# A change to a kernel

A Trainium2 kernel in raw Bass. Each change is traced through the code before it is run; then its result is given, and at the end why.

## The inputs

From the reference program:

~~~python
D_MODEL = 1024
BATCH = 1
SEQ = 512
DEPTH = 2
N_A = DEPTH // 2
N_B = DEPTH - N_A
POOL_WINDOWS = (2, 4, 8, 16)
N_GROUPS = len(POOL_WINDOWS)
GROUP_DIM = D_MODEL // N_GROUPS
N_HEADS = 8
HEAD_DIM = D_MODEL // (2 * N_HEADS)
V_DIM = 2 * HEAD_DIM
QK_WIDTH = N_HEADS * 2 * HEAD_DIM
V_WIDTH = N_HEADS * V_DIM
D_FF = 4 * D_MODEL
N_BUCKETS = 32
MAX_DISTANCE = 128
Q_BLOCK = 128
EPS = 1e-6
kernel_name = "yoco_pool_diffattn_hybrid"
_drawn_inputs = setup_inputs
def setup_inputs(seed: int = 0) -> dict:
    key = jax.random.key(seed)
    ks = jax.random.split(key, 24)
    f = jnp.float32
    nrm = lambda k, shape, sc: jax.random.normal(k, shape, f) * sc
    return {
        "x": nrm(ks[0], (BATCH, SEQ, D_MODEL), 1.0),
        "norm_mix": 1.0 + nrm(ks[1], (DEPTH, D_MODEL), 0.05),
        "norm_mlp": 1.0 + nrm(ks[2], (DEPTH, D_MODEL), 0.05),
        "pool_w": nrm(ks[3], (N_A, N_GROUPS, GROUP_DIM, GROUP_DIM), GROUP_DIM ** -0.5),
        "pool_scale": 1.0 + nrm(ks[4], (N_A, D_MODEL), 0.05),
        "kv_norm": 1.0 + nrm(ks[5], (D_MODEL,), 0.05),
        "w_kv": nrm(ks[6], (D_MODEL, QK_WIDTH + V_WIDTH), D_MODEL ** -0.5),
        "k_norm": 1.0 + nrm(ks[7], (HEAD_DIM,), 0.05),
        "rel_bias": nrm(ks[8], (N_BUCKETS, N_HEADS), 0.5),
        "w_q": nrm(ks[9], (N_B, D_MODEL, QK_WIDTH), D_MODEL ** -0.5),
        "q_norm": 1.0 + nrm(ks[10], (N_B, HEAD_DIM), 0.05),
        "lam_q1": nrm(ks[11], (N_B, HEAD_DIM), 0.1),
        "lam_k1": nrm(ks[12], (N_B, HEAD_DIM), 0.1),
        "lam_q2": nrm(ks[13], (N_B, HEAD_DIM), 0.1),
        "lam_k2": nrm(ks[14], (N_B, HEAD_DIM), 0.1),
        "subln": 1.0 + nrm(ks[15], (N_B, V_DIM), 0.05),
        "w_o": nrm(ks[16], (N_B, V_WIDTH, D_MODEL), V_WIDTH ** -0.5),
        "w_mlp_in": nrm(ks[17], (DEPTH, D_MODEL, D_FF), D_MODEL ** -0.5),
        "w_mlp_out": nrm(ks[18], (DEPTH, D_FF, D_MODEL), D_FF ** -0.5),
    }
def setup_inputs(seed=0):
    import zlib
    import numpy as np
    out = dict(_drawn_inputs(seed))
    spreads = {}
    factors = {'k_norm': 5.429,
     'q_norm': 5.02,
     'lam_k1': 3.189,
     'lam_q2': 3.628,
     'lam_k2': 5.322,
     'subln': 3.271}
    for name, (base, spread) in spreads.items():
        noise = np.random.default_rng([zlib.crc32(name.encode()), seed]).standard_normal(out[name].shape)
        drawn = base * np.exp(spread * noise) if base else spread * noise
        out[name] = __import__('jax').numpy.asarray(drawn.astype(out[name].dtype))
    for name, factor in factors.items():
        out[name] = (out[name] * factor).astype(out[name].dtype)
    return out
~~~

## The kernel

This version passes the check below. Parts that the changes do not touch are left out, as marked.

~~~python
import math
import numpy as np
import concourse.bass as bass
from concourse import mybir
from contextlib import ExitStack
D = 1024
S = 512
P = 128
KC = D // P
TT = S // P
WINDOWS = (2, 4, 8, 16)
G = len(WINDOWS)
# ... lines 13 to 23 left out
UNIT = 2048
# ... lines 25 to 31 left out
NQ, NPAIR, TH = 4, 4, S // 2
A11, A12, A22, S3, S1, S2, S4, A21 = range(8)
N_OP = 7
P1, P5, P2, P6, P3, P7, P4 = range(7)
OPERAND = (A11, S1, A12, S2, S4, S3, A22)
OUT_RAW = (1, 0, 3, 0, 2, 1, 0)
N_IN = NQ * NPAIR
def u_in(l, n):
    return U_MLP[l] + n + 7 * max(0, (n - 1) // NPAIR)
def u_out(l, q, p):
    return U_MLP[l] + min(NPAIR * q + 5, N_IN) + 7 * q + p
# ... lines 43 to 62 left out
def build_program(nc, x, norm_mix, norm_mlp, pool_w, pool_scale, kv_norm, w_kv, k_norm, rel_bias,
# ... lines 64 to 68 left out
    with ctx:
        def sb(name, shape, dt=F32):
            return ctx.enter_context(nc.sbuf_tensor(name, shape, dt))
        def sem(name):
            return ctx.enter_context(nc.semaphore(name))
        xT = sb("xT", [P, KC, S])
        raw = [sb(f"raw{i}", [P, UNIT]) for i in range(2)]
        w_high_buf = [sb(f"w_high{i}", [P, UNIT], F32R) for i in range(2)]
        w_low_buf = [sb(f"w_low{i}", [P, UNIT], F32R) for i in range(2)]
# ... lines 78 to 121 left out
        relu_buf = [region(i * S, S) for i in range(2)]
        pre = [region(at, 8 * TH).rearrange("p (s n) -> p s n", n=TH) for at in (1024, 4096)]
        ring = [region(2048 + i * S, S) for i in range(2)]
        ssum = region(3072, S)
        rexp = region(4096, S)
        kv_sq = region(6400, KC * S).rearrange("p (c t) -> p c t", c=KC)
        out_sb = region(6400, TT * D).rearrange("p (i d) -> p i d", i=TT)
        mlp_raw = [[raw[0][:, :], raw[1][:, :], region(6400, UNIT), region(6400 + UNIT, UNIT)],
                   [raw[0][:, :], raw[1][:, :]] + [xT[:, 4 * i:4 * i + 4, :].rearrange("p k n -> p (k n)") for i in range(2)]]
        a_high_flat = a_high_buf[:, :, :].rearrange("p k n -> p (k n)")
        a_low_flat = a_low_buf[:, :, :].rearrange("p k n -> p (k n)")
        def operand(flat, n, first, last=None):
            at = (n % NPAIR) * N_OP * TH
            return flat[:, at + first * TH:at + (first + 1 if last is None else last) * TH]
        x_tok = region(0, TT * D).rearrange("p (i d) -> p i d", i=TT)
        h_tok = region(4096, TT * D).rearrange("p (i d) -> p i d", i=TT)
        band_sb = region(8192, 2 * G * BAND).rearrange("p (f g n) -> p f g n", f=2, g=G)
        param_rows = region(9344, P)
        bucket_sb = region(9472, S)
        bias_rows = region(9984, REL)
        lam_sb = region(10624, 4 * HD).rearrange("p (v d) -> p v d", v=4)
        lam_junk = region(10880, HD)
        P1_AT = [0, 128, 384, 768]
        def p1(i):
            return p1_all[:, P1_AT[i]:P1_AT[i] + P * (i + 1)]
        m_high_buf, m_low_buf = a_high_buf[:, KC:2 * KC, :], a_low_buf[:, KC:2 * KC, :]
        ACT_CHUNKS, DVE_CHUNKS = (4, 5, 6, 7, 0), (1, 2, 3)
        k_hi, k_lo = a_high_buf[:, 8, :], a_low_buf[:, 8, :]
        q_hi, q_lo = a_high_buf[:, 9, :], a_low_buf[:, 9, :]
        v_hi, v_lo = a_high_buf[:, 11, :], a_low_buf[:, 11, :]
        def w_o_high(k):
            return a_high_buf[:, (10, 15)[k] if k < 2 else k, :]
        def w_o_low(k):
            return a_low_buf[:, (10, 15)[k] if k < 2 else k, :]
        AT_PLACE = [(0, 0), (1, 0), (2, 0), (1, 384)]
        AT_COLS = [512, 512, 256]
        bank = [ctx.enter_context(nc.psum_tensor(f"bank{i}", [P, S], F32)) for i in range(8)]
        O, I = bank[0:4], bank[4:8]
        tail_bank = (O[3], I[0])
        scratch_rows = nc.dram_tensor("bias_rows_by_distance", (H, REL), F32, kind="Internal").ap()
        scratch = nc.dram_tensor("bias_by_distance", (H, P, REL), F32, kind="Internal").ap()
        x_landed = [sem(f"x_landed{i}") for i in range(TT)]
        bands_landed = sem("bands_landed")
        params_landed = sem("params_landed")
        gains_landed = sem("gains_landed")
        lam_landed = sem("lam_landed")
        bias_in_landed = sem("bias_in_landed")
        w_landed = [sem(f"w_landed{i}") for i in range(4)]
        t1_landed = sem("t1_landed")
        t3_landed = sem("t3_landed")
        t4_landed = sem("t4_landed")
        bias_stored = sem("bias_stored")
        bias_spread = sem("bias_spread")
        t_landed = sem("t_landed")
        out_stored = sem("out_stored")
        w_high = sem("w_high")
        w_low = sem("w_low")
        pool_half_high = sem("pool_half_high")
        pool_half_low = sem("pool_half_low")
        mixed_high = sem("mixed_high")
        mixed_low = sem("mixed_low")
# ... lines 183 to 188 stand in the diff
        pool_low = sem("pool_low")
        w_used = sem("w_used")
        consts_ready = sem("consts_ready")
        zeros_ready = sem("zeros_ready")
        const_steps = sem("const_steps")
        params_turned = sem("params_turned")
        params_ready = sem("params_ready")
        bias_done = sem("bias_done")
        bias_rows_ready = sem("bias_rows_ready")
        tok_sq = sem("tok_sq")
        tok_last_sq = sem("tok_last_sq")
        tok_rooted = sem("tok_rooted")
        tok_inverse = sem("tok_inverse")
        h_tok_ready = sem("h_tok_ready")
        xt_done = sem("xt_done")
        xt_copied = sem("xt_copied")
        mix_done = sem("mix_done")
        pool_done = sem("pool_done")
        lam_dot = sem("lam_dot")
        lam_exp = sem("lam_exp")
        lam_ready = sem("lam_ready")
        x_ready = sem("x_ready")
        h_high = sem("h_high")
        h_low = sem("h_low")
        norm_sq = sem("norm_sq")
        norm_sum = sem("norm_sum")
        norm_stat = sem("norm_stat")
        norm_reduced = sem("norm_reduced")
        norm_rooted = sem("norm_rooted")
        norm_inverse = sem("norm_inverse")
        norm_spread = sem("norm_spread")
        norm_turned = sem("norm_turned")
        rstd_ready = sem("rstd_ready")
        in_first = sem("in_first")
        z_taken = sem("z_taken")
# ... lines 224 to 227 left out
        tile_done = sem("tile_done")
        tile_taken = sem("tile_taken")
# ... lines 230 to 273 left out
        o_inverse = sem("o_inverse")
        o_spread = sem("o_spread")
        o_turned = sem("o_turned")
        o_ready = sem("o_ready")
        y_turned = sem("y_turned")
        y_copied = [sem(f"y_copied{i}") for i in range(2)]
        X_POOL = len(DVE_CHUNKS)
        X_WO = X_POOL + 8
        H_MLP, H_K, H_Q, H_O = (0, 32), 8, 16, 24
        NORM_MLP, NORM_KV = (0, 2), 1
        KV_ORDER = (4, 5, 6, 7, 0, 1, 2, 3)
        WARM_UP = 8
        POOL_UNITS = [1] + [U_HEAD + 2 + 2 * h for h in range(H)]
        landed, loads = {U_POOL: 16}, [16, 0, 0, 0]
        def count_load(key, slot, n=1):
            loads[slot] += 16 * n
            landed[key] = loads[slot]
        for l in range(2):
            for n in range(5):
                count_load(u_in(l, n), in_raw(n))
            for q in range(NQ):
                if q:
                    for n in range(4 * q + 1, min(4 * q + 5, N_IN)):
                        count_load(u_in(l, n), in_raw(n))
                count_load((l, q, "t1"), 0)
                count_load(u_out(l, q, P1), 1)
                count_load(u_out(l, q, P2), 3)
                count_load(u_out(l, q, P3), 2)
                count_load((l, q, "t3"), 1)
            if l == 0:
                HEAD_LOADS = loads[0] + 16, loads[1] + 32
                loads[0] += 16 * H
                loads[1] += 32 * H
                for u in range(U_WO, U_WO + 4):
                    count_load(u, u % 2, 2 if u == U_WO else 1)
        def kq_landed(n):
# ... lines 310 to 316 stand in the diff
            return 17 * l + n + 1
        pool_v = pool_w[0].rearrange("g (k p) n -> p g k n", p=P)
        wk_v = w_kv.rearrange("(k p) n -> p k n", p=P)
        wq_v = w_q[0].rearrange("(k p) n -> p k n", p=P)
        wo_v = w_o[0].rearrange("(k p) n -> p k n", p=P)
        win_v = [w_mlp_in[l].rearrange("(k p) n -> p k n", p=P) for l in range(2)]
        wout_v = [w_mlp_out[l].rearrange("(q k r p) n -> p q r k n", q=NQ, r=2, p=P) for l in range(2)]
        def w_out_block(l, q, row, col):
            return wout_v[l][:, q, row, :, col * S:(col + 1) * S]
        def tile3(t, k):
            return t[:, :].rearrange("p (k n) -> p k n", k=k)
        block = ctx.enter_context(nc.Block())
        @block.sync
        def _(sp):
            for i in range(TT):
                sp.dma_start(x_tok[:, i, :], x[0, i * P:(i + 1) * P, :]).then_inc(x_landed[i], 16)
            sp.dma_start(band_sb, bands).then_inc(bands_landed, 16)
            sp.dma_start(raw[0][:, :].rearrange("p (g k n) -> p g k n", g=G, k=GD // P), pool_v).then_inc(w_landed[0], 16)
            sp.dma_start(tile3(raw[1], KC), win_v[0][:, :, 0:2 * P]).then_inc(w_landed[1], 16)
            sp.dma_start(bucket_sb[0:NB, :], bucket_rows).then_inc(bias_in_landed, 16)
            sp.dma_start(rel_sb[:, :], rel_bias).then_inc(bias_in_landed, 16)
            for v, lam in enumerate((lam_q1, lam_k1, lam_q2, lam_k2)):
                sp.dma_start(lam_sb[:, v, :], lam[0:1, :].to_broadcast([P, HD])).then_inc(lam_landed, 16)
            def slot_free(u):
                sp.wait_ge(w_low, u - 1)
            def load_in(l, n):
                r = in_raw(n)
                sp.dma_start(tile3(mlp_raw[l][r], KC), win_v[l][:, :, 2 * P * n:2 * P * (n + 1)]).then_inc(w_landed[r], 16)
            def load_out(l, q, row, col, r):
                sp.dma_start(tile3(mlp_raw[l][r], NPAIR), w_out_block(l, q, row, col)).then_inc(w_landed[r], 16)
            def load_mlp(l):
                if l == 1:
                    slot_free(u_in(l, 0))
                    load_in(l, 0)
                slot_free(u_in(l, 1))
# ... lines 352 to 355 left out
                for q in range(NQ):
                    if q:
                        sp.wait_ge(w_low, u_out(l, q - 1, P3) + 1)
                        load_in(l, 4 * q + 1)
                        sp.wait_ge(w_low, u_out(l, q - 1, P7) + 1)
                        load_in(l, 4 * q + 2)
                        sp.wait_ge(w_low, u_out(l, q - 1, P2) + 1)
                        load_in(l, 4 * q + 3)
                        sp.wait_ge(w_low, u_out(l, q - 1, P4) + 1)
# ... lines 365 to 367 left out
                    if 0 < q < NQ - 1:
# ... lines 369 to 382 left out
                    if 0 < q < NQ - 1:
                        sp.wait_ge(w_low, u_in(l, 4 * q + 4) + 1)
                    load_out(l, q, 1, 1, 2)
                    sp.wait_ge(w_low, u_out(l, q, P1) + 1)
# ... lines 387 to 406 left out
            for p, half, f in ((P2, 0, 0), (P3, 0, 1), (P7, 1, 1), (P4, 1, 0)):
                for t in range(2):
                    i = 2 * half + t
                    if p == P4 and t == 1:
                        sp.wait_ge(tail_taken, 1)
                        sp.dma_start(out[0, i * P:(i + 1) * P, 0:TH], out_sb[:, i, 0:TH]).then_inc(out_stored, 16)
                        sp.wait_ge(tile_taken, taken(1, NQ - 1, p, t))
                        sp.dma_start(out[0, i * P:(i + 1) * P, TH:S], out_sb[:, i, TH:S]).then_inc(out_stored, 16)
                        continue
                    sp.wait_ge(tile_taken, taken(1, NQ - 1, p, t))
                    sp.dma_start(out[0, i * P:(i + 1) * P, f * S:(f + 1) * S], out_sb[:, i, f * S:(f + 1) * S])\
# ... lines 418 to 420 left out
        def _(pool):
# ... lines 422 to 436 left out
            def split_low(u):
                pool.wait_ge(w_high, u + 1)
                pool.tensor_tensor(w_low_buf[u % 2][:, :], raw[u % 2][:, :], w_high_buf[u % 2][:, :].bitcast(F32), ALU.subtract)\
                    .then_inc(pool_low, 1)
            def split_low_halves(h, u):
                if h:
                    pool.wait_ge(half_high, h + 1)
                    pool.tensor_tensor(w_low_buf[1][:, 0:UNIT // 2], raw[1][:, 0:UNIT // 2], w_high_buf[1][:, 0:UNIT // 2].bitcast(F32),
# ... lines 445 to 447 left out
                pool.tensor_tensor(w_low_buf[1][:, UNIT // 2:], raw[1][:, UNIT // 2:], w_high_buf[1][:, UNIT // 2:].bitcast(F32),
# ... lines 449 to 456 left out
            def add_blocks(l):
                for q in range(NQ):
                    pool.wait_ge(w_landed[0], landed[l, q, "t1"])
                    pool.dma_start(tile3(mlp_raw[l][0], NPAIR), w_out_block(l, q, 0, 1), accum_op=ALU.add).then_inc(t1_landed, 16)
                    pool.wait_ge(w_landed[1], landed[l, q, "t3"])
                    pool.dma_start(tile3(mlp_raw[l][1], NPAIR), w_out_block(l, q, 1, 1), accum_op=ALU.add).then_inc(t3_landed, 16)
                    pool.wait_ge(w_low, u_out(l, q, P6) + 1)
                    pool.dma_start(tile3(mlp_raw[l][0], NPAIR), w_out_block(l, q, 1, 0), accum_op=ALU.add).then_inc(t4_landed, 16)
# ... lines 465 to 477 left out
        def _(act):
            def split_high(u, s, landed_count, src, landing, cols=UNIT):
                act.wait_ge(landing, landed_count)
                if not isinstance(u, int) or u >= 2:
                    act.wait_ge(w_used, u - 1)
                act.activation(w_high_buf[s][:, 0:cols], src[:, 0:cols], ACT.Copy).then_inc(w_high, 1)
# ... lines 484 to 487 left out
            def split_high_first(n, landed_count):
                act.wait_ge(w_landed[1], landed_count)
                act.wait_ge(k_proj, n)
                act.activation(w_high_buf[1][:, 0:UNIT // 2], raw[1][:, 0:UNIT // 2], ACT.Copy).then_inc(half_high, 1)
            def split_high_rest(u):
                act.wait_ge(w_used, u - 1)
                act.activation(w_high_buf[1][:, UNIT // 2:], raw[1][:, UNIT // 2:], ACT.Copy).then_inc(w_high, 1)
# ... lines 495 to 509 left out
            def prep_kv(dst, gain, chunks):
                for c in chunks:
                    act.wait_ge(tile_taken, taken(0, NQ - 1, P4 if c < 4 else P7, c // 2 % 2))
# ... lines 513 to 515 left out
            def split_out(l, q, p):
                u, n = u_out(l, q, p), NQ * l + q + 1
                if p == P5:
                    act.wait_ge(t1_landed, 16 * n)
                elif p == P6:
                    act.wait_ge(t2_ready, n)
                elif p == P7:
                    act.wait_ge(t3_landed, 16 * n)
                elif p == P4:
# ... lines 525 to 527 left out
                act.wait_ge(w_used, u - 1)
                act.activation(w_high_buf[u % 2][:, :], mlp_raw[l][OUT_RAW[p]], ACT.Copy).then_inc(w_high, 1)
# ... lines 530 to 537 left out
            def operand_high(l, n, first, last):
                if n >= NPAIR:
                    act.wait_ge(w_used, u_out(l, n // NPAIR - 1, P4) + 1)
# ... lines 541 to 545 left out
            def mlp(l):
# ... lines 547 to 555 left out
                for n in range(2, N_IN):
                    if n % 4 == 0 or n == N_IN - 1:
                        split_out(l, n // NPAIR if n == N_IN - 1 else n // NPAIR - 1, P1)
# ... lines 559 to 568 left out
                    if n % 4 == 0:
                        out_quarter(l, n // NPAIR - 1)
                out_quarter(l, NQ - 1)
            def out_quarter(l, q):
                split_out(l, q, P5)
                if q == NQ - 1:
                    operands_high(l, N_IN - 1, A12)
                for p in (P2, P6, P3, P7, P4):
                    split_out(l, q, p)
                if q < NQ - 1:
# ... lines 579 to 612 left out
            act.activation(w_high_buf[0][:, 0:UNIT // 2], raw[0][:, 0:UNIT // 2], ACT.Copy).then_inc(pool_half_high, 1)
# ... lines 614 to 616 left out
            act.activation(w_high_buf[0][:, UNIT // 2:], raw[0][:, UNIT // 2:], ACT.Copy).then_inc(w_high, 1)
# ... lines 618 to 630 left out
            def kv_squares(places):
                for place in places:
                    c = KV_ORDER[place]
                    act.wait_ge(tile_taken, taken(0, NQ - 1, P4 if c < 4 else P7, c // 2 % 2))
# ... lines 635 to 638 left out
            def copy_q(n):
                act.wait_ge(w_used, U_HEAD + 1 + 2 * n)
# ... lines 641 to 644 left out
            def square_q(n):
                act.wait_ge(w_used, U_HEAD + 1 + 2 * n)
# ... lines 647 to 738 left out
            act.wait_ge(w_used, U_WO - 1)
# ... lines 740 to 761 left out
            def copy_residual(f):
                for i in (0, 2):
                    act.wait_ge(y_turned, 4 * f + i + 1)
                    act.activation(out_sb[:, i, f * S:(f + 1) * S], O[i][:, :], ACT.Copy).then_inc(y_copied[0], 1)
            mlp(1)
        @block.vector
        def _(dve):
            def f32(t):
                return t.bitcast(F32)
            def split_low(u, s, cols=UNIT, src=None):
                src = raw[s] if src is None else src
                dve.wait_ge(w_high, u + 1)
                dve.tensor_tensor(w_low_buf[s][:, 0:cols], src[:, 0:cols], f32(w_high_buf[s][:, 0:cols]), ALU.subtract)\
# ... lines 775 to 785 left out
            def norm_sums(n, chunks=range(1, KC)):
                for c in chunks:
# ... lines 788 to 790 left out
                    dve.tensor_tensor(ssum, ssum, ring[(c - 1) % 2], ALU.add).then_inc(norm_sum, 1)
            def norm_reduce(n):
                dve.wait_ge(norm_stat, n + 1)
                dve.tensor_reduce(norm_total[:, :], O[3][:, :].rearrange("p (i d) -> p i d", i=TT), mybir.AxisListType.X, ALU.add)\
# ... lines 795 to 807 left out
            def split_out(l, q, p):
                split_low(u_out(l, q, p), u_out(l, q, p) % 2, src=mlp_raw[l][OUT_RAW[p]])
            def split_t1(l, q):
                u, half = u_out(l, q, P5), UNIT // 2
                s, src = u % 2, mlp_raw[l][OUT_RAW[P5]]
                dve.wait_ge(w_high, u + 1)
                dve.tensor_tensor(w_low_buf[s][:, 0:half], src[:, 0:half], f32(w_high_buf[s][:, 0:half]), ALU.subtract).then_inc(t1_half_low, 1)
                dve.tensor_tensor(w_low_buf[s][:, half:], src[:, half:], f32(w_high_buf[s][:, half:]), ALU.subtract).then_inc(w_low, 1)
            def relu(l, n, j):
                cc = 2 * (N_IN * l + n) + j
                if j == 0:
                    dve.wait_ge(in_first, N_IN * l + n + 1)
                else:
                    dve.wait_ge(w_used, u_in(l, n) + 1)
                if cc >= 2:
                    dve.wait_ge(z_squared, cc - 1)
                dve.scalar_tensor_tensor(relu_buf[j], I[2 * (n % 2) + j][:, :], 0.0, rstd_bc, ALU.max, ALU.mult).then_inc(z_taken, 1)
            def operand_sums(l, n):
                b, m = pre[n % 2], N_IN * l + n
                dve.wait_ge(z_squared, 2 * m + 2)
                dve.tensor_tensor(b[:, S3:S1 + 1, :], b[:, A11:A22 + 1:2, :], b[:, A21:A21 + 1, :].to_broadcast([P, 2, TH]), ALU.subtract)\
                   .then_inc(s_step, 1)
                dve.wait_ge(s_step, 2 * m + 1)
                dve.scalar_tensor_tensor(b[:, S2, :], b[:, S1, :], -1.0, b[:, A11, :], ALU.mult, ALU.subtract).then_inc(s_step, 1)
                dve.wait_ge(s_step, 2 * m + 2)
                dve.scalar_tensor_tensor(b[:, S4, :], b[:, S2, :], -1.0, b[:, A12, :], ALU.mult, ALU.subtract).then_inc(s_ready, 1)
            def operand_low(l, n, first, last, count):
                dve.wait_ge(a_high, count)
                dve.tensor_tensor(operand(a_low_flat, n, first, last), pre[n % 2][:, first:last, :].rearrange("p s n -> p (s n)"),
                                  f32(operand(a_high_flat, n, first, last)), ALU.subtract).then_inc(a_low, 1)
            def operands_low(l, n, first=0):
                dve.wait_ge(s_ready, N_IN * l + n + 1)
                operand_low(l, n, first, N_OP, a_count(l, n) + (1 if first else 0))
            def block(l, row, col, t):
                if l == 0:
                    return xT[:, 4 * col + 2 * t:4 * col + 2 * t + 2, row * TH:(row + 1) * TH]
                return out_sb[:, 2 * row + t, col * S:(col + 1) * S]
# ... lines 845 to 853 stand in the diff
                src = acc[t][:, :].rearrange("p (m n) -> p m n", m=2) if l == 0 else acc[t][:, :]
                dve.tensor_tensor(x, x, src, op).then_inc(tile_taken, 1)
            def take_1(l, q, t):
                take(l, q, P1, t, O[0:2], 0, 0, ALU.add)
            def take_5(l, q, t):
                take(l, q, P5, t, O[2:4], 1, 1, ALU.subtract)
            def take_2(l, q, t):
                take(l, q, P2, t, I[2:4], 0, 0, ALU.add)
            def take_6(l, q, t):
                take(l, q, P6, t, O[0:2], 0, 1, ALU.subtract)
            def take_3(l, q, t):
# ... lines 865 to 880 stand in the diff
            def add_t2(l, q):
                t = mlp_raw[l][0]
                dve.wait_ge(w_low, u_out(l, q, P5) + 1)
                dve.wait_ge(w_landed[2], landed[u_out(l, q, P3)])
                dve.tensor_tensor(t, t, mlp_raw[l][2], ALU.add).then_inc(t2_ready, 1)
            def out_quarter(l, q):
                if q == NQ - 1:
                    operand_sums(l, N_IN - 1)
                split_t1(l, q)
                if q == NQ - 1:
                    operands_low(l, N_IN - 1, A12)
                    split_out(l, q, P2)
                    add_t2(l, q)
                    take_1(l, q, 0)
                else:
                    take_1(l, q, 0)
                    add_t2(l, q)
                    split_out(l, q, P2)
                take_1(l, q, 1)
                take_5(l, q, 0)
                take_5(l, q, 1)
                split_out(l, q, P6)
                take_2(l, q, 0)
                take_2(l, q, 1)
                split_out(l, q, P3)
                take_6(l, q, 0)
                take_6(l, q, 1)
                split_out(l, q, P7)
                take_3(l, q, 0)
                take_3(l, q, 1)
                split_out(l, q, P4)
                take_7(l, q, 0)
# ... lines 913 to 923 stand in the diff
                if l == 1 and q == NQ - 1:
                    take_last()
                else:
                    take_4(l, q, 1)
                if l == 0 and q == NQ - 1:
                    split_low(U_HEAD + 1, 0, 1024)
            def prep_kv(places):
                prep_x(H_K, h_high_buf, h_low_buf, C_KV, places, KV_ORDER)
            def mlp(l):
                split_in(l, 1)
                norm_sums(NORM_MLP[l], range(1 if l == 0 else 4, KC))
                split_in(l, 2)
                norm_reduce(NORM_MLP[l])
                norm_invert(NORM_MLP[l])
                norm_keep(NORM_MLP[l])
                relu(l, 0, 0)
                relu(l, 0, 1)
                operand_sums(l, 0)
                operands_low(l, 0)
                relu(l, 1, 0)
                relu(l, 1, 1)
                for n in range(2, N_IN):
                    operand_sums(l, n - 1)
                    if n % 4 == 0 or n == N_IN - 1:
                        split_out(l, n // NPAIR if n == N_IN - 1 else n // NPAIR - 1, P1)
                    else:
                        split_in(l, n + 1)
                    operands_low(l, n - 1)
                    if l == 1 and n in (3, 4):
                        copy_residual(n - 3)
                    relu(l, n, 0)
                    if n == N_IN - 1:
                        operand_low(l, n, A11, A11 + 1, a_count(l, n))
                    relu(l, n, 1)
                    if n % 4 == 0:
                        if l == 1 and n == 4:
                            dve.wait_ge(y_copied[0], 4)
                        out_quarter(l, n // NPAIR - 1)
                out_quarter(l, NQ - 1)
            def copy_residual(f):
                for i in (1, 3):
                    dve.wait_ge(y_turned, 4 * f + i + 1)
                    dve.tensor_copy(out_sb[:, i, f * S:(f + 1) * S], O[i][:, :]).then_inc(y_copied[1], 1)
# ... lines 967 to 977 left out
            dve.tensor_tensor_reduce(out=h_tok[:, TT - 1, S:], in0=x_tok[:, TT - 1, S:], in1=x_tok[:, TT - 1, S:], scale=1.0, scalar=0.0,
                                     op0=ALU.mult, op1=ALU.add, accum_out=tok_last[:, 0:1]).then_inc(tok_last_sq, 1)
# ... lines 980 to 982 left out
            dve.tensor_tensor(tok_last[:, 1:2], tok_last[:, 0:1], tok_ss[:, TT - 1:TT], ALU.add).then_inc(tok_last_sq, 1)
# ... lines 984 to 994 left out
            def add_pooled(c):
                if c < KC - 1:
                    dve.wait_ge(pool_done, c + 1)
                else:
                    dve.wait_ge(w_used, 1)
                dve.scalar_tensor_tensor(xT[:, c, :], O[c % 4][:, :], params[:, C_PSCALE + c:C_PSCALE + c + 1], xT[:, c, :],
                                         ALU.mult, ALU.add).then_inc(x_ready, 1)
# ... lines 1002 to 1006 left out
            dve.tensor_tensor(w_low_buf[0][:, 0:UNIT // 2], raw[0][:, 0:UNIT // 2], f32(w_high_buf[0][:, 0:UNIT // 2]), ALU.subtract)\
# ... lines 1008 to 1011 left out
            dve.tensor_tensor(w_low_buf[0][:, UNIT // 2:], raw[0][:, UNIT // 2:], f32(w_high_buf[0][:, UNIT // 2:]), ALU.subtract)\
# ... lines 1013 to 1035 left out
            for b in range(2):
                dve.tensor_tensor_reduce(out=lam_junk, in0=lam_sb[:, 2 * b, :], in1=lam_sb[:, 2 * b + 1, :], scale=1.0,
                                         scalar=0.0, op0=ALU.mult, op1=ALU.add, accum_out=lam_dots[:, b:b + 1]).then_inc(lam_dot, 1)
                dve.wait_ge(lam_dot, b + 1)
            mlp(0)
            def take_v(n):
                dve.wait_ge(w_used, U_HEAD + 2 + 2 * n)
                dve.tensor_tensor(vf, I[2][:, :], rstd_bc, ALU.mult).then_inc(vf_ready, 1)
            def kq_reduce(n, b, turned, half):
                dve.wait_ge(turned, n + 1)
                dve.tensor_reduce(kq_sum_buf[:, 8 * half:8 * half + 8], b[:, :].rearrange("p (g d) -> p g d", d=HD),
                                  mybir.AxisListType.X, ALU.add).then_inc(kq_sum, 1)
            def kq_add_eps(n):
                dve.wait_ge(kq_sum, 2 * n + 2)
                dve.tensor_tensor(kq_sum_buf[:, :], kq_sum_buf[:, :], kq_eps[:, :], ALU.add).then_inc(kq_total, 1)
# ... lines 1051 to 1073 left out
            def o_sums(m, b):
                dve.wait_ge(osq_turned, m + 1)
                dve.tensor_reduce(o_sum_buf[:, :], b[:, :].rearrange("p (i d) -> p i d", i=TT), mybir.AxisListType.X, ALU.add).then_inc(o_sum, 1)
# ... lines 1077 to 1079 left out
            def scores(h, i):
# ... lines 1081 to 1084 left out
                for c in range(2):
                    j = 2 * i + c
                    t = p1(i) if c == 0 else p2_ring[i % 2][:, 0:P * (i + 1)]
                    dve.tensor_tensor_reduce(out=t, in0=O[j % 4][:, 0:P * (i + 1)], in1=bias_tile[:, P * (3 - i):S],
                                             scale=-1.0, scalar=-MASKED, op0=ALU.add, op1=ALU.min,
                                             accum_out=neg_max[:, j:j + 1]).then_inc(s_taken, 1)
            def combine(h, i):
# ... lines 1092 to 1097 left out
                dve.scalar_tensor_tensor(p1(i), p1(i), row_inv[:, 2 * i:2 * i + 1], t2, ALU.mult, ALU.add).then_inc(a_ready, 1)
# ... lines 1099 to 1116 left out
            dve.wait_ge(tile_taken, taken(0, NQ - 1, P4, 1))
            prep_kv(range(4, KC))
            prep_x(H_Q, a_high_buf, a_low_buf, C_MIX + KC)
            for step, half in enumerate((4, 2, 1)):
# ... lines 1121 to 1123 left out
                dve.tensor_tensor(kv_sq[:, 0:half, :], kv_sq[:, 0:half, :], kv_sq[:, half:2 * half, :], ALU.add).then_inc(kv_summed, 1)
            dve.wait_ge(half_high, 1)
            dve.tensor_tensor(w_low_buf[1][:, 0:UNIT // 2], raw[1][:, 0:UNIT // 2], f32(w_high_buf[1][:, 0:UNIT // 2]), ALU.subtract)\
# ... lines 1127 to 1146 left out
            dve.tensor_tensor(w_low_buf[0][:, 0:1024], raw[0][:, 0:1024], f32(w_high_buf[0][:, 0:1024]), ALU.subtract).then_inc(second_v_low, 1)
            dve.wait_ge(lam_exp, 1)
            dve.tensor_scalar(neg_lam[:, :], lam_exps[:, 1:2], lam_exps[:, 0:1], -LAMBDA_INIT, ALU.subtract, ALU.add).then_inc(lam_ready, 1)
# ... lines 1150 to 1215 left out
            for f in range(NF):
                acc = I if f == 0 else O
                for m in range(4):
                    if m < 3:
                        dve.wait_ge(out_done, 3 * f + m + 1)
                    else:
                        dve.wait_ge(w_used, U_WO + 2 * f + 2)
                    dve.tensor_tensor(xT[:, 4 * f + m, :], xT[:, 4 * f + m, :], acc[m][:, :], ALU.add).then_inc(x_ready, 1)
# ... lines 1224 to 1233 left out
        def _(pe):
            def product(acc, w_hi, w_lo, m_hi, m_lo, start, stop, onto=False):
                pe.matmul(acc, w_hi, m_hi, start=start, stop=False, skip_group_check=onto)
                pe.matmul(acc, w_hi, m_lo, start=False, stop=False, skip_group_check=onto)
                return pe.matmul(acc, w_lo, m_hi, start=False, stop=stop, skip_group_check=onto)
            def column(s, at):
                return w_high_buf[s][:, at:at + P], w_low_buf[s][:, at:at + P]
            def norm_stats(n):
                if n == NORM_KV:
                    pe.wait_ge(kv_summed, 3)
                else:
                    pe.wait_ge(norm_sum, 7 * (n // 2 + 1))
                sums = kv_sq[:, 0, :] if n == NORM_KV else ssum
                for i in range(TT):
                    last = pe.transpose(O[3][:, i * P:(i + 1) * P], sums[:, i * P:(i + 1) * P], ident[:, :])
                last.then_inc(norm_stat, 1)
            def norm_turn(n, b=O[2]):
                pe.wait_ge(norm_spread, n + 1)
                for i in range(TT):
                    last = pe.transpose(b[:, i * P:(i + 1) * P], rexp[:, i * P:(i + 1) * P], ident[:, :])
                last.then_inc(norm_turned, 1)
            def in_unit(l, n, h_base=None, hooks={}):
                u = u_in(l, n)
                pe.wait_ge(w_low, u + 1)
                for j in range(2):
                    acc = I[2 * (n % 2) + j]
                    cc = 2 * (N_IN * l + n) + j
                    if cc >= 4:
                        pe.wait_ge(z_taken, cc - 3)
                    if n >= 5 and n % 4 == 1:
                        pe.wait_ge(tile_taken, taken(l, n // 4 - 1, P2, j))
                    for kc in range(KC):
                        if h_base is not None and j == 0:
                            pe.wait_ge(h_low, h_base + kc + 1)
                        if (j, kc) in hooks:
                            hooks[j, kc]()
                        w_hi, w_lo = column(u % 2, kc * 2 * P + j * P)
                        last = product(acc[:, :], w_hi, w_lo, h_high_buf[:, kc, :], h_low_buf[:, kc, :], kc == 0, kc == KC - 1)
                    last.then_inc(in_first if j == 0 else w_used, 1)
            def out_product(l, q, p, acc, fresh):
                u = u_out(l, q, p)
                if p == P5:
                    pe.wait_ge(t1_half_low, NQ * l + q + 1)
                else:
# ... lines 1278 to 1286 stand in the diff
                    elif p == P2:
                        pe.wait_ge(z_taken, 2 * (N_IN * l + 4 * q + 3) + t + 1)
                    elif p == P6:
                        pe.wait_ge(tile_taken, taken(l, q, P1, t))
                    elif p == P3:
                        pe.wait_ge(tile_taken, taken(l, q, P5, t))
# ... lines 1293 to 1299 stand in the diff
                    for k in range(NPAIR):
                        n = NPAIR * q + k
                        start, stop = fresh and k == 0, k == NPAIR - 1
                        if p == P5 and t == 0 and k == 2:
                            pe.wait_ge(w_low, u + 1)
                        if p == P1:
                            pe.wait_ge(a_low, a_count(l, n))
                        elif n == N_IN - 1:
                            pe.wait_ge(a_low, a_count(l, n) + 1)
                        a_hi, a_lo = operand(a_high_flat, n, OPERAND[p]), operand(a_low_flat, n, OPERAND[p])
                        if l == 0:
                            for m in range(2):
                                last = product(acc[t][:, m * TH:(m + 1) * TH], *column(u % 2, k * S + (2 * t + m) * P), a_hi, a_lo,
                                               start and m == 0, stop and m == 1, not fresh)
                        else:
                            tile, w = slice(t * P, (t + 1) * P), slice(k * S, (k + 1) * S)
                            last = product(acc[t][:, :], a_hi[:, tile], a_lo[:, tile], w_high_buf[u % 2][:, w], w_low_buf[u % 2][:, w],
                                           start, stop, not fresh)
                    if t == 0:
                        last.then_inc(tile_done, 1)
                last.then_inc(w_used, 1)
            def last_tile(u):
                tile = slice(P, 2 * P)
                for m in range(2):
                    for k in range(NPAIR):
                        a_hi, a_lo = operand(a_high_flat, N_IN - NPAIR + k, A22), operand(a_low_flat, N_IN - NPAIR + k, A22)
                        w = slice(k * S + m * TH, k * S + (m + 1) * TH)
                        last = product(tail_bank[m][:, m * TH:(m + 1) * TH], a_hi[:, tile], a_lo[:, tile], w_high_buf[u % 2][:, w], w_low_buf[u % 2][:, w],
                                       k == 0, k == NPAIR - 1)
                    if m == 0:
                        last.then_inc(tail_done, 1)
                return last
            def out_quarter(l, q):
                out_product(l, q, P1, O[0:2], True)
                out_product(l, q, P5, O[2:4], True)
                out_product(l, q, P2, I[2:4], True)
# ... lines 1336 to 1342 stand in the diff
                for n in range(2, N_IN):
                    in_unit(l, n)
                    if l == 1 and n in (2, 3):
                        turn_stream(n - 2)
                    if n >= 4 and n % 4 == 0:
                        out_quarter(l, n // NPAIR - 1)
                out_quarter(l, NQ - 1)
            def turn_stream(f):
                pe.wait_ge(x_ready, X_WO + 8)
                pe.wait_ge(rstd_ready, NORM_MLP[1] + 1)
                for i in range(TT):
                    if f:
                        pe.wait_ge(y_copied[i % 2], i // 2 + 1)
                    for m in range(4):
                        last = pe.transpose(O[i][:, m * P:(m + 1) * P], xT[:, 4 * f + m, i * P:(i + 1) * P], ident[:, :])
                    last.then_inc(y_turned, 1)
            pe.wait_ge(zeros_ready, 1)
            for _ in range(WARM_UP):
                pe.matmul(I[3][:, :], a_high_buf[:, 0, 0:P], a_high_buf[:, 0, :], start=True, stop=True)
            pe.wait_ge(consts_ready, 1)
            for i in range(TT):
                pe.wait_ge(x_landed[i], 16)
                for c in range(KC):
                    if i == TT - 1 and c == KC - 1:
                        pe.wait_ge(params_ready, 1)
                    last = pe.transpose(bank[c][:, i * P:(i + 1) * P], x_tok[:, i, c * P:(c + 1) * P], ident[:, :])
                last.then_inc(xt_done, 1)
                if i == TT - 2:
                    pe.wait_ge(params_landed, 16 * 4)
                    pe.wait_ge(gains_landed, 16 * 3)
                    pe.transpose(I[3][:, (TT - 1) * P:(TT - 1) * P + N_PARAM], param_rows[0:N_PARAM, :], ident[0:N_PARAM, 0:N_PARAM])\
                      .then_inc(params_turned, 1)
            pe.wait_ge(bands_landed, 16)
            pe.wait_ge(params_ready, 1)
            def mix(c):
# ... lines 1378 to 1389 left out
            def pool_group(g, second=lambda: None):
                pe.wait_ge(mixed_low, 2 * g + 2)
                for c in (2 * g, 2 * g + 1):
# ... lines 1393 to 1398 left out
                    for kc in range(GD // P):
                        w_hi, w_lo = column(0, (2 * g + kc) * GD + (c % 2) * P)
                        last = product(O[c % 4][:, :], w_hi, w_lo, m_high_buf[:, 2 * g + kc, :], m_low_buf[:, 2 * g + kc, :],
                                       kc == 0, kc == GD // P - 1)
                    last.then_inc(pool_done if c < KC - 1 else w_used, 1)
# ... lines 1404 to 1420 left out
            def project(u, s, at, acc, hi, lo, done, places=range(KC), ready=None, order=range(KC)):
                for place in places:
# ... lines 1423 to 1426 left out
                    last = product(acc[:, :], w_hi, w_lo, hi[:, kc, :], lo[:, kc, :], place == 0, place == KC - 1)
# ... lines 1428 to 1479 left out
            def values(h, acc):
                pe.wait_ge(at_low, 3 * h + 3)
                for j in range(TT):
                    b, at = AT_PLACE[j]
                    n = S - j * P
                    last = product(acc[:, j * P:S], v_hi[:, j * P:(j + 1) * P], v_lo[:, j * P:(j + 1) * P],
# ... lines 1486 to 1494 left out
            project(U_HEAD, 1, 1024, I[1], a_high_buf, a_low_buf, w_used, range(6, KC), ready=H_Q)
# ... lines 1496 to 1499 left out
            project(U_HEAD + 1, 0, 0, I[2], h_high_buf, h_low_buf, w_used, range(7, KC), order=KV_ORDER)
# ... lines 1501 to 1506 left out
            def head(h, first):
# ... lines 1508 to 1512 left out
                project(None, 1, 1024, I[1], a_high_buf, a_low_buf, w_used)
# ... lines 1514 to 1528 left out
                project(None, 0, 0, I[2], h_high_buf, h_low_buf, w_used, range(7 if first else 5, KC))
# ... lines 1530 to 1537 left out
            def wo_part(u, q, f, kks, banks=range(4)):
                acc = I if f == 0 else O
                for kk in kks:
                    k = 4 * q + kk
                    pe.wait_ge(h_low, H_O + k + 1)
                    for m in banks:
# ... lines 1544 to 1548 left out
                        last = product(acc[m][:, :], w_hi, w_lo, w_o_high(k), w_o_low(k), k == 0, k == KC - 1)
# ... lines 1550 to 1553 left out
            wo_part(U_WO, 0, 0, range(4)).then_inc(w_used, 1)
# ... lines 1555 to 1568 left out
            wo_part(U_WO + 1, 1, 0, [3]).then_inc(w_used, 1)
            wo_part(U_WO + 2, 0, 1, range(2, 4), [1, 2, 3])
            wo_part(U_WO + 2, 0, 1, range(4), [0]).then_inc(w_used, 1)
            pe.wait_ge(w_low, U_WO + 4)
            wo_part(U_WO + 3, 1, 1, range(4)).then_inc(w_used, 1)
# ... lines 1574 to 1588 left out
~~~

## The check

Each version is built for the chip and then run in the instruction-level simulator with its race detector on. The run must end, and the outputs must be finite and agree with the reference within bounds. A version can fail by a data race, a semaphore race, a deadlock, NaN or inf, wrong values, a read of memory that it has not written, or a refusal by the build. The simulator fills memory that was never written with NaN and refuses most reads of bytes that still belong to an earlier tile.

## Change 1, to the kernel above

~~~diff
--- before.py
+++ after.py
@@ -183,6 +183,7 @@
         second_v_low = sem("second_v_low")
         t1_half_low = sem("t1_half_low")
         tail_done = sem("tail_done")
+        x_tile_taken = sem("x_tile_taken")
         tail_taken = sem("tail_taken")
         half_high = sem("half_high")
         half_low = sem("half_low")
@@ -310,7 +311,7 @@
             return HEAD_LOADS[1] + 32 * n
         def v_landed(n):
             return HEAD_LOADS[0] + 16 * n
-        TAKEN = [(p, t) for p in (P1, P5, P2, P6, P3, P7) for t in range(2)] + [("c21", 0), ("c21", 1), (P4, 0), (P4, 1)]
+        TAKEN = [(p, t) for p in (P1, P5, P2, P6, P3, P7, P4) for t in range(2)]
         def taken(l, q, p, t):
             return len(TAKEN) * (NQ * l + q) + TAKEN.index((p, t)) + 1
         def a_count(l, n):
@@ -845,9 +846,9 @@
             def take(l, q, p, t, acc, row, col, op):
                 count = taken(l, q, p, t)
                 if t == 0:
-                    dve.wait_ge(tile_done, 7 * (NQ * l + q) + (P7 if p == "c21" else p) + 1)
+                    dve.wait_ge(tile_done, 7 * (NQ * l + q) + p + 1)
                 else:
-                    dve.wait_ge(w_used, u_out(l, q, P7 if p == "c21" else p) + 1)
+                    dve.wait_ge(w_used, u_out(l, q, p) + 1)
                 if count > 2:
                     dve.wait_ge(tile_taken, count - 2)
                 x = block(l, row, col, t)
@@ -865,16 +866,14 @@
                 take(l, q, P3, t, O[2:4], 0, 1, ALU.subtract)
             def take_7(l, q, t):
                 take(l, q, P7, t, O[0:2], 1, 1, ALU.subtract)
-            def take_c21(l, q, t):
-                take(l, q, "c21", t, O[0:2], 1, 0, ALU.add)
             def take_4(l, q, t):
-                take(l, q, P4, t, O[2:4], 1, 0, ALU.add)
+                take(l, q, P4, t, O[0:2], 1, 0, ALU.add)
             def take_last():
                 for m in range(2):
                     cols = slice(m * TH, (m + 1) * TH)
                     if m == 0:
                         dve.wait_ge(tail_done, 1)
-                        dve.wait_ge(tile_taken, taken(1, NQ - 1, P4, 1) - 2)
+                        dve.wait_ge(x_tile_taken, 1)
                     else:
                         dve.wait_ge(w_used, u_out(1, NQ - 1, P4) + 1)
                     dve.tensor_tensor(out_sb[:, 3, cols], out_sb[:, 3, cols], tail_bank[m][:, cols], ALU.add).then_inc(tail_taken if m == 0 else tile_taken, 1)
@@ -913,11 +912,12 @@
                 take_7(l, q, 1)
                 if q < NQ - 1:
                     split_in(l, 4 * q + 5)
-                take_c21(l, q, 0)
-                take_c21(l, q, 1)
                 if l == 0 and q == NQ - 1:
                     split_low(U_HEAD, 1)
                     prep_kv(range(2))
+                if l == 1 and q == NQ - 1:
+                    dve.wait_ge(tile_taken, taken(1, NQ - 2, P4, 1))
+                    dve.tensor_tensor(out_sb[:, 3, 0:S], out_sb[:, 3, 0:S], O[1][:, :], ALU.add).then_inc(x_tile_taken, 1)
                 take_4(l, q, 0)
                 if l == 0 and q == NQ - 1:
                     prep_kv(range(2, 4))
@@ -1278,9 +1278,9 @@
                     pe.wait_ge(w_low, u + 1)
                 for t in range(2):
                     if p == P1 and q:
-                        pe.wait_ge(tile_taken, taken(l, q - 1, "c21", t))
+                        pe.wait_ge(tile_taken, taken(l, q - 1, P4, t))
                     elif p == P5 and q:
-                        pe.wait_ge(tile_taken, taken(l, q - 1, P4, t))
+                        pe.wait_ge(tile_taken, taken(l, q - 1, P3, t))
                     elif p == P1 and l == 1:
                         pe.wait_ge(y_copied[0], 4)
                         pe.wait_ge(y_copied[1], 4)
@@ -1293,7 +1293,7 @@
                     elif p == P7:
                         pe.wait_ge(tile_taken, taken(l, q, P6, t))
                     elif p == P4:
-                        pe.wait_ge(tile_taken, taken(l, q, P3, t))
+                        pe.wait_ge(tile_taken, taken(l, q, P7, t))
                     if l == 1 and q == NQ - 1 and p == P4 and t == 1:
                         last = last_tile(u)
                         continue
@@ -1336,7 +1336,7 @@
                 out_product(l, q, P6, O[0:2], False)
                 out_product(l, q, P3, O[2:4], False)
                 out_product(l, q, P7, O[0:2], False)
-                out_product(l, q, P4, O[2:4], True)
+                out_product(l, q, P4, O[0:2], False)
             def mlp(l):
                 in_unit(l, 0, h_base=H_MLP[l])
                 in_unit(l, 1, hooks={(0, 4): lambda: norm_stats(NORM_MLP[l]), (1, 4): lambda: norm_turn(NORM_MLP[l])})
~~~

### Trace

1. Hunks, in order.
- Adds semaphore `x_tile_taken`.
- `TAKEN` drops the two "c21" entries: 14 entries per quarter, P4 at indices 12 and 13.
- `take` loses the "c21" mapping onto `P7`.
- `take_c21` goes. `take_4` reads `O[0:2]` instead of `O[2:4]`. `take_last` waits on `x_tile_taken` instead of on `tile_taken`.
- DVE `out_quarter`: the two c21 takes go. For l=1, q=3 a new add of `O[1]` into `out_sb[:, 3, 0:S]` appears.
- PE waits: P1 of a later quarter waits on P4 takes, P5 on P3 takes, P4 on P7 takes.
- PE: the P4 product goes to `O[0:2]` with `fresh` False.

2. Does the arithmetic survive? The old `O[0:2]` chain is P1, then P6 and P7 with `fresh` False. Its value P1+P6+P7 was added to block (1,0) by c21, and a fresh P4 was added to the same block with `ALU.add`. Now P4 accumulates onto P1+P6+P7, and one `ALU.add` puts the four-term sum into (1,0). Both old signs were plus, so the result is equal up to fp32 rounding. `take_7` must read before P4 is added; step 4 covers that.

3. Accumulation bits. P1 calls `product` with `start` true at k=0; for l=0 only at m=0, and m=1 finds clear bits and overwrites. By the Trainium skill's PSUM page a start clears bits over the whole bank and quadrants written, and a matmul without it adds where the bit is set. P6, P7 and now P4 have `start = fresh and k == 0` = False. P1 covers columns 0 to 511 of `O[0]` and `O[1]`, so all bits P4 meets are set. No other start lands in those banks within a quarter: P2 uses `I[2:4]`, P3 and P5 use `O[2:4]`. `skip_group_check` is `not fresh` = True, which suits reopening the group.

4. Can PE overwrite `O[0]` while `take_7` reads it? P4 with t=0 waits `tile_taken >= taken(l, q, P7, 0)`. For l=0, q=0 that is 11; increments run P1 1-2, P5 3-4, P2 5-6, P6 7-8, P3 9-10, P7 11-12, P4 13-14. DVE order is `take_1`, `take_5`, `take_2`, `take_6`, `take_3`, `take_7`, `take_4`, the same as TAKEN. Value 11 therefore means `take_7(…,0)` finished. t=1 waits 12. Both closed.

5. Do the `count - 2` waits still cover earlier writes of the same block? P7 t=0 (11) waits 9, and the earlier writer of (1,1) is P5 at 3. P3 t=0 (9) waits 7, its (0,1) predecessor P6 t=0. P4 t=0 (13) waits 11; its predecessor on (1,0) is the previous quarter's P4, 14 lower. P2 t=0 (5) waits 3, and P1 is at 1. A middle quarter, l=0, q=2: P4 t=1 has count 42, waits 40, predecessor 28. All closed.

6. Cross-quarter bank reuse. P1 of quarter q starts fresh in `O[0:2]`; the last reader is now `take_4(l, q-1, t)`, and the wait names `taken(l, q - 1, P4, t)`: for l=0, q=1, values 13 and 14. P5 starts fresh in `O[2:4]`; the last reader is `take_3`, and the wait names P3: 9 and 10. PE reaches either only after its own earlier products. Both close.

7. Could the new P4 wait form a cycle? DVE issues `split_out(l, q, P4)` before `take_7`. PE P4 needs `w_low` for that unit and 11. `take_7(…,0)` needs `tile_done >= 7*(…)+P7+1` = 6 for the first quarter, from P7 t=0, which PE issues before P4. `take_7(…,1)` needs `w_used` from P7. `take_4(…,0)` needs tile_done 7, from P4 t=0. For q<3, `split_in(l, 4*q+5)` lies between and asks for a weight split; its `w_used` need is for an earlier buffer user, as `act.wait_ge(w_used, u - 1)` shows for the printed splits. For l=0, q=3 `split_low(U_HEAD, 1)` and `prep_kv(range(2))` follow `take_7`, and chunks 4 and 5 wait on P7 t=0 = 53, already issued. No cycle shows.

8. l=1, q=3 tail. PE P4 t=0 accumulates into `O[0]`. At t=1 it waits P7 t=1 = 14*7+12 = 110, then `last_tile` writes `O[3]` columns 0:256 and `I[0]` columns 256:512, both starting fresh. Is `O[3]` free? Its last reader, `take_3(1,3,1)`, is count 108, below 110. `I[0]` was last read by the relu of n=14; P2 waited `z_taken` at 2*(16+15)+t+1, beyond that relu. `last_tile` contains only P4, so P1+P6+P7 for this tile must come from `O[1]`.

9. Does the new add supply it correctly? `block(1, 1, 0, 1)` is `out_sb[:, 3, 0:S]`, the exact target, and `O[1]` still holds P1+P6+P7 because P4 t=1 never touches it. DVE already waited P7's `w_used` in `take_7(1,3,1)`, so the matmuls have completed. The target's previous writer is `take_4(1,2,1)`, count 14*6+14 = 98, and the new wait names exactly that. PE is at that time in `O[0]`, `O[3]` or `I[0]`, never `O[1]`, so there is no bank collision. One PSUM input and an SBUF fp32 output are legal for VectorE.

10. Is the read-after-write in `take_last` ordered? The Trainium skill's VectorE page says DRAIN does not make a same-engine read-after-write safe. m=0 waits `x_tile_taken >= 1`, the new add's only increment. m=1 on the other half issues after that wait. Halves m=0 and m=1 are disjoint columns. `tail_done` and P4's `w_used` cover the PE writes.

11. Stores. `tile_taken` ends at 112: `take_4(1,3,0)` gives 111 and m=1 gives 112, m=0 raising `tail_taken`. Sync stores row tile 2 after 111, `out_sb[:, 3, 0:TH]` after `tail_taken`, and `TH:S` after 112. The new add precedes both tail adds through `x_tile_taken`. Closed.

12. Users of `taken` elsewhere. `prep_kv` and `kv_squares` ask for P4 when c<4 and P7 otherwise. These are still the last writes to column halves 0 and 1. The DVE wait before `prep_kv(range(4, KC))` is `taken(0, NQ-1, P4, 1)` = 56, reached by `take_4(0,3,1)`.

13. After mlp(0), may PE reuse `O[0]` or `O[1]` before the now later `take_4` read? `norm_stats(1)` uses `O[3]` and `norm_turn` by default `O[2]`. The printed projections use `I[1]` and `I[2]`. `scores` reads `O[j % 4]` after normed q and k, whose preparation follows `take_4` on DVE. The bank of the first k projection is in left-out lines; nothing printed puts it in `O[0:2]`. For mlp(1), `y_copied` and the x waits precede P1.

14. One more semaphore: the full total cannot be formed, since declarations are partly left out, but growth is one.

15. Weighing: no fault was found. The riskiest access is the new add of `O[1]` into `out_sb[:, 3, 0:S]`, closed by P7's `w_used` wait, the wait for 98, and `dve.wait_ge(x_tile_taken, 1)` before the tail add. The residue is the unseen bank use after mlp(0). The forecast is a pass.

Verdict before the run: it passes the check (chance of passing: 90 in 100).

### Result

The version passed the check. It also gave the right result on a Trainium2 chip.

## Why change 1 passed

A near version failed with a data race:

~~~text
PsumBankConflict: PSUM bank conflict (core 0): DVE READ(bank1) and the earlier PE WRITE(bank1) both use PSUM bank 1, partitions 0-31, and nothing orders them: the earlier instruction is PE instruction #5102 and engine DVE is only synchronized with PE instructions through #5090.
Prior Instruction I-8034 :  PE Matmult out=[dt.float32@bank1_set+256:[[512, 128], [1, 256]]] in=[dt.float32r@w_high0_set+1792:[[2048, 128], [1, 256]], dt.float32r@a_low_buf_set+6016:[[8192, 128], [1, 128]]] start_tensor_calc=False stop_tensor_calc=True tile_size=(128, 128) tile_position=(0, 0)  update:S[w_used]++1
[cut]
~~~

From that version to this one:

~~~diff
--- before.py
+++ after.py
@@ -158,4 +158,5 @@
         bank = [ctx.enter_context(nc.psum_tensor(f"bank{i}", [P, S], F32)) for i in range(8)]
         O, I = bank[0:4], bank[4:8]
+        tail_bank = (O[3], I[0])
         scratch_rows = nc.dram_tensor("bias_rows_by_distance", (H, REL), F32, kind="Internal").ap()
         scratch = nc.dram_tensor("bias_by_distance", (H, P, REL), F32, kind="Internal").ap()
@@ -183,4 +184,5 @@
         t1_half_low = sem("t1_half_low")
         tail_done = sem("tail_done")
+        x_tile_taken = sem("x_tile_taken")
         tail_taken = sem("tail_taken")
         half_high = sem("half_high")
@@ -872,8 +874,8 @@
                     if m == 0:
                         dve.wait_ge(tail_done, 1)
-                        dve.wait_ge(tile_taken, taken(1, NQ - 1, P4, 1) - 2)
+                        dve.wait_ge(x_tile_taken, 1)
                     else:
                         dve.wait_ge(w_used, u_out(1, NQ - 1, P4) + 1)
-                    dve.tensor_tensor(out_sb[:, 3, cols], out_sb[:, 3, cols], O[1][:, cols], ALU.add).then_inc(tail_taken if m == 0 else tile_taken, 1)
+                    dve.tensor_tensor(out_sb[:, 3, cols], out_sb[:, 3, cols], tail_bank[m][:, cols], ALU.add).then_inc(tail_taken if m == 0 else tile_taken, 1)
             def add_t2(l, q):
                 t = mlp_raw[l][0]
@@ -914,4 +916,7 @@
                     split_low(U_HEAD, 1)
                     prep_kv(range(2))
+                if l == 1 and q == NQ - 1:
+                    dve.wait_ge(tile_taken, taken(1, NQ - 2, P4, 1))
+                    dve.tensor_tensor(out_sb[:, 3, 0:S], out_sb[:, 3, 0:S], O[1][:, :], ALU.add).then_inc(x_tile_taken, 1)
                 take_4(l, q, 0)
                 if l == 0 and q == NQ - 1:
@@ -1291,5 +1296,5 @@
                         pe.wait_ge(tile_taken, taken(l, q, P7, t))
                     if l == 1 and q == NQ - 1 and p == P4 and t == 1:
-                        last = last_tile(u, acc[t])
+                        last = last_tile(u)
                         continue
                     for k in range(NPAIR):
@@ -1314,5 +1319,5 @@
                         last.then_inc(tile_done, 1)
                 last.then_inc(w_used, 1)
-            def last_tile(u, b):
+            def last_tile(u):
                 tile = slice(P, 2 * P)
                 for m in range(2):
@@ -1320,6 +1325,6 @@
                         a_hi, a_lo = operand(a_high_flat, N_IN - NPAIR + k, A22), operand(a_low_flat, N_IN - NPAIR + k, A22)
                         w = slice(k * S + m * TH, k * S + (m + 1) * TH)
-                        last = product(b[:, m * TH:(m + 1) * TH], a_hi[:, tile], a_lo[:, tile], w_high_buf[u % 2][:, w], w_low_buf[u % 2][:, w],
-                                       False, k == NPAIR - 1, True)
+                        last = product(tail_bank[m][:, m * TH:(m + 1) * TH], a_hi[:, tile], a_lo[:, tile], w_high_buf[u % 2][:, w], w_low_buf[u % 2][:, w],
+                                       k == 0, k == NPAIR - 1)
                     if m == 0:
                         last.then_inc(tail_done, 1)
~~~

The easiest place to break is row tile 3 of the last quarter. `take_4` now reads `O[0:2]`, so P1+P6+P7 for that tile stays in `O[1]` (bank 1), while `take_last` reads the first half while PE still multiplies the second. In the near version `last_tile(u, acc[t])` accumulated both halves onto `O[1]`. The message names the last such matmul: `bank1_set+256`, `w_high0_set+1792` (3·512+256), `update:S[w_used]++1`. The DVE instruction is not printed, but DVE was synchronized only through #5090, 12 instructions before #5102. The second half is 12 matmuls (four `k`, three each), so #5090 is the one that raises `tail_done`, and the read is the m=0 add on `O[1][:, cols]`, whose wait covers only the first half. Disjoint columns do not help: the Trainium skill's PSUM page makes the hazard one of bank and quadrant, and the message agrees.

Here `tail_bank[m]` puts the halves in `O[3]` (bank 3) and `I[0]` (bank 4), each with `k == 0` as start, so DVE reads bank 3 while PE fills bank 4. The sum left in `O[1]` is taken by the added `tensor_tensor`, after `take_7`'s wait on P7's `w_used` and with no later PE write to that bank in the tail. `dve.wait_ge(x_tile_taken, 1)` orders it before the tail adds on the same `out_sb[:, 3, ...]`. Elsewhere P4 enters `O[0:2]` only after `taken(l, q, P7, t)`.

The trace in hindsight. The forecast was right, by the right cause. Steps 8 and 9 decided it: the tail writes bank 3 and bank 4, the add reads bank 1 after P7 completes, and 110, 108 and 98 recount correctly. Step 10 closes the read after write. Step 7 leaned on split waits partly left out, and step 13 on the unseen bank of the first k projection; the simulator pass settles both for the simulator, and the chip's right result is one separate observation. Step 14 formed no semaphore total; the build succeeded with the one added.

To carry over. When a PSUM accumulator is read in halves while PE still works on the tile, check that the half being read and the half being written lie in different banks or different quadrants, and that any partial sum left in the old bank is added once, behind a wait that covers the matmuls that made it.
